# A change to a kernel

A Trainium2 kernel in Tile for eight cores. Each change is traced through the code before it is run; then its result is given, and at the end why.

## The inputs

From the reference program:

~~~python
D_MODEL = 1024
BATCH = 1
SEQ = 1024
DEPTH = 1
N_META = 16
EPS = 1e-6
D_FF = 2816
CHUNK = 64
A_DK = 128
A_DV = 128
A_HEADS = D_MODEL // A_DV
A_CONV = 4
A_WK = A_HEADS * A_DK
A_WV = A_HEADS * A_DV
B_N = 64
B_HEADS = D_MODEL // B_N
B_W = B_HEADS * B_N
W_LORA = 64
AA_LORA = 64
G_LORA = 160
B_GN_EPS = B_N * 1e-5
B_COLS = 3 * B_W + W_LORA + AA_LORA + G_LORA
IN_SIZES = (A_WK, A_WK, A_WV, A_WV, A_HEADS, A_HEADS, B_COLS, D_MODEL, D_MODEL)
IN_TOTAL = sum(IN_SIZES)
kernel_name = "meta_macaron_deltanet_rwkv7_hybrid"
~~~

The reference program's inputs, by name, type and shape, before any split over the cores:

~~~text
x: bfloat16 [1, 1024, 1024]
meta_tokens: bfloat16 [16, 1024]
ffn1_norm: bfloat16 [1, 1024]
ffn1_w_gu: bfloat16 [1, 1024, 5632]
ffn1_w_down: bfloat16 [1, 2816, 1024]
mix_norm: bfloat16 [1, 1024]
w_in: bfloat16 [1, 1024, 9520]
a_conv_w: bfloat16 [1, 4, 3072]
a_log_rate: bfloat16 [1, 8]
a_dt_bias: bfloat16 [1, 8]
a_out_norm: bfloat16 [1, 128]
b_shift_mu: bfloat16 [1, 3360]
b_w0: bfloat16 [1, 1024]
b_w_up: bfloat16 [1, 64, 1024]
b_a0: bfloat16 [1, 1024]
b_a_up: bfloat16 [1, 64, 1024]
b_g_up: bfloat16 [1, 160, 1024]
b_k_k: bfloat16 [1, 1024]
b_k_a: bfloat16 [1, 1024]
b_r_k: bfloat16 [1, 16, 64]
b_ln_gain: bfloat16 [1, 1024]
b_ln_bias: bfloat16 [1, 1024]
w_out: bfloat16 [1, 1024, 1024]
ffn2_norm: bfloat16 [1, 1024]
ffn2_w_gu: bfloat16 [1, 1024, 5632]
ffn2_w_down: bfloat16 [1, 2816, 1024]
final_norm: bfloat16 [1024]
~~~

## The kernel

This version passes the check below. Parts that the changes do not touch are left out, as marked.

~~~python
import math
from contextlib import ExitStack
import concourse.bass as bass
from concourse import mybir
from concourse.kernels.custom_comms import mesh
from concourse.libnrt import TRN2_NUM_CORES_PER_NODE as NODE
from concourse.libnrt import PhysicalAddress, get_dma_mask_from_physical, logical_to_physical_core_id
F = mybir.dt.float32
B = mybir.dt.bfloat16
A = mybir.AluOpType
AF = mybir.ActivationFunctionType
G8 = [list(range(8))]
ALL = ("core_a", "core_b", "hbm")
P = 128
S = 1152
NB = 9
# ... lines 17 to 40 left out
def gather_to_first(tc, cc, dsts, srcs):
# ... lines 42 to 45 left out
    for arm in tc.SwitchCoreId([mybir.EngineType.Pool], n=NODE if tabs[0] == tabs[1] else 4 * NODE):
# ... lines 47 to 49 left out
        for dst, src, sem in zip(dsts, srcs, cc.sems):
            cc.remote_dma(dst[:, rank, :], src, remote_sem=sem, pid=pa.pnc, routing_id=pa.rid, dma_engine_mask=mask)
        if rank == 0:
            inc = sum(bin(m).count("1") for _, to, m in tab.values() if to == phys)
            for dst, sem in zip(dsts, cc.sems):
                cc.wait_inc(sem, inc, acquire=[dst[:]])
# ... lines 56 to 58 left out
def pair_send(tc, cc, transfers, sems):
    tabs = [peers(0), peers(1)]
    for arm in tc.SwitchCoreId([mybir.EngineType.Pool], n=NODE if tabs[0] == tabs[1] else 4 * NODE):
        phys, mask = tabs[arm.node_id_4 & 1][arm.pa.phys]
        pa = PhysicalAddress.from_phys(phys)
        for (dst, src), sem in zip(transfers, sems):
            cc.remote_dma(dst, src, remote_sem=sem, pid=pa.pnc, routing_id=pa.rid, dma_engine_mask=mask)
# ... lines 66 to 68 left out
def kernel(tc, ins, outs):
    nc = tc.nc
    V, ACT, PE, PL, SP = nc.vector, nc.scalar, nc.tensor, nc.gpsimd, nc.sync
    with ExitStack() as top:
# ... lines 73 to 77 left out
        def ps(shape, dt=F, name=None):
            cnt[0] += 1
            return psp.tile(shape, dt, name=name or f"ps{cnt[0]}", tag="ps")
        def copy(i, out, in_):
            if i % 2 == 0:
                ACT.activation(out, in_, AF.Copy)
            else:
                V.tensor_copy(out, in_)
# ... lines 86 to 101 left out
        idb = cst.tile([P, P], B, name="idb")
        ones = cst.tile([P, P], B, name="ones")
        bones = cst.tile([P, P], B, name="bones")
# ... lines 105 to 111 left out
        msk = cst.tile([P, 2, P], B, name="msk")
# ... lines 113 to 126 left out
        NR = 30
# ... lines 128 to 130 left out
        def prow_load(key, n, src, w=P):
# ... lines 132 to 147 left out
        PL.dma_start(out=sc2[:, 0:1], in_=ins["a_log_rate"][0:1, 0:1].to_broadcast([P, 1]))
        PL.dma_start(out=sc2[:, 1:2], in_=ins["a_dt_bias"][0:1, 0:1].to_broadcast([P, 1]))
# ... lines 150 to 154 left out
        def col(key, j=0, n=P):
            if key in ("ffn1_norm", "mix_norm", "ffn2_norm"):
                return pcn[0:n, rows[key] + j : rows[key] + j + 1]
            return pc[0:n, rows[key] + j : rows[key] + j + 1]
# ... lines 159 to 163 left out
        def norm_T(pool, src, gkey, n, out):
            sq = pool.tile([P, 8, n], B, name=f"sq{gkey}")
# ... lines 166 to 176 left out
        def norm_split(pool, src, gkey, n, outs_):
            sq = pool.tile([P, 8, n], B, name=f"sq{gkey}")
# ... lines 179 to 228 left out
        with tc.sbuf_pool(name="f1", bufs=1) as f1:
# ... lines 230 to 293 left out
            with tc.collective(replica_groups=G8, shared_outs=[ev[0][:], ev[1][:], evl[:]], sems=3) as cc:
                sent = [(ev[i][:], u2[:, 4 * i : 4 * i + 4, :]) for i in range(2)] + [(evl[:], lo[:])]
                for (dst, src), sem in zip(sent, cc.sems):
                    cc.remote_dma_broadcast_einops(dst, src, remote_sem=sem, repeat="R p k t -> S p R k t")
                for (dst, _), sem in zip(sent, cc.sems):
                    cc.wait_inc(sem, 16, acquire=[dst])
# ... lines 300 to 320 left out
        merged = cst.tile([P, 1024], B, name="merged")
# ... lines 322 to 333 left out
        with tc.sbuf_pool(name="f2", bufs=1, reuse_waits="tile") as f2:
# ... lines 335 to 375 left out
            for t in fall:
                PL.memset(t[:], 0.0)
            with tc.collective(replica_groups=G8, shared_outs=[t[:] for t in fall], sems=2, alternate_barrier_sems=True) as cc:
                for h in range(2):
                    hs = slice(512 * h, 512 * h + 512)
# ... lines 381 to 386 left out
class Sched:
# ... lines 388 to 390 left out
    def __init__(self):
        self.clock = {"PE": 0.0, "V": 0.0, "ACT": 0.0, "PL": 0.0}
# ... lines 393 to 402 left out
    def rel(self, n=1):
        self.banks = sorted(self.banks + [self.dep] * n)
    def done(self, *names):
        for x in names:
            self.ev.setdefault(x, self.dep)
# ... lines 408 to 418 left out
    def run(self, gens):
        live = []
        for g in gens:
            task = K()
            task.gen, task.want, task.ready = g, 0, 0.0
            live.append(task)
        while live:
            ts = [(self.start(t), t) for t in live]
            ok = [x for x, _ in ts if x is not None]
            assert ok, [(t.gen.__name__, t.want) for t in live]
            m = min(ok) + self.SLACK
            at, task = next((x, t) for x, t in ts if x is not None and x <= m)
            if isinstance(task.want, int):
                del self.banks[: task.want]
                ready = task.ready
                if task.want:
                    ready = at
            else:
                ready = at
            self.ready = self.dep = ready
            self.eng = None
            try:
                task.want = next(task.gen)
                task.ready = self.dep + (self.HOP if self.eng else 0.0)
            except StopIteration:
                live.remove(task)
class Timed:
    def __init__(self, eng, name, sc):
        self._eng, self._name, self._sc = eng, name, sc
    def __getattr__(self, op):
        f = getattr(self._eng, op)
        name, sc = self._name, self._sc
        def call(*a, **kw):
            i = f(*a, **kw)
            n = math.prod(a[0].shape[1:])
# ... lines 454 to 457 left out
            elif name == "PL":
# ... lines 459 to 462 left out
                c = 60 + 0.3 * n
            else:
                psum = any("PSUM" in str(getattr(x, "space", "")) for x in a[1:3])
                c = 65 + n * (1.04 if op == "scalar_tensor_tensor" or psum else 0.52 if op != "tensor_scalar" else 0.28)
            sc.note(name, c)
            return i
        return call
def mix(tc, nc, ins, mx, ps, g):
    sc = Sched()
    V, ACT, PE, PL = (Timed(e, n, sc) for e, n in ((nc.vector, "V"), (nc.scalar, "ACT"), (nc.tensor, "PE"), (nc.gpsimd, "PL")))
    SP = nc.sync
    idb, ones, bones, msk, lvm, rst, sel, onf = (g[k] for k in ("idb", "ones", "bones", "msk", "lvm", "rst", "sel", "onf"))
# ... lines 475 to 481 stand in the diff
        if sc.clock["ACT"] <= sc.clock["V"] + 200:
            ACT.activation(out, in_, AF.Copy)
        else:
            V.tensor_copy(out, in_)
    def tb(name, shape=None):
        return mx.tile(shape or [P, S], B, name=name, tag="b", bufs=NBUF_B)
    def tf(name, shape=None, dt=F):
        return mx.tile(shape or [P, S], dt, name=name, tag="f", bufs=NBUF_F)
    def blk(t, b):
        return t[:, 128 * b : 128 * b + 128]
    def d3(t):
        return t[:].rearrange("p (b t) -> p b t", t=P)
    R64 = slice(64, S)
    X_ = slice(128, S)
    cc = [0]
    def evac(out, in_):
        cc[0] += 1
        copy(cc[0], out, in_)
    phases = {"p": [], "s": [], "r": [], "e": [], "q": []}
    before = {"s": "p", "r": "s", "e": "r", "q": "e"}
    def act(ph, *a, **kw):
        i = ACT.activation(*a, **kw)
        if ph in before:
            for o in phases[before[ph]]:
                nosync(i, o)
        later = list(phases)[list(phases).index(ph) + 1 :]
        assert not any(phases[x] for x in later), (ph, later)
        phases[ph].append(i)
        return i
    def zero64(t, n=P):
        PL.memset(t[0:n, 0:64], 0.0)
    def bcast(m, n, k=NB):
        return m.unsqueeze(1).to_broadcast([P, n, P])
    def chunked(t, cols=R64):
        return t[:, cols].rearrange("p (c t) -> p c t", t=64)
    def proj(m0, mn, put):
        for i in range(3):
            yield 1
            p = ps([P, 384], name=f"pj{m0}_{i}")
            for k in range(8):
                lt = win[:, k, m0 : m0 + mn]
                if i < 2:
                    mm = PE.matmul(p[0:mn, :], lt, ev[k // 4][:, 3 * i : 3 * i + 3, k % 4, 0:128], start=(k == 0), stop=(k == 7))
                else:
                    PE.matmul(p[0:mn, 0:256], lt, ev[k // 4][:, 6:8, k % 4, 0:128], start=(k == 0), stop=(k == 7), skip_group_check=True)
                    PE.matmul(p[0:mn, 256:272], lt, ev[k // 4][:, 0:8, k % 4, 128:130], start=False, stop=(k == 7), skip_group_check=True)
# ... lines 528 to 530 left out
            if i < 2:
                put(p[0:mn, :], slice(128 + 384 * i, 512 + 384 * i))
            else:
                put(p[0:mn, 0:256], slice(896, 1152))
                put(p[0:mn, 256:272], slice(112, 128))
            rel()
    def raw(name, m0):
        t = tb(name)
        PL.memset(t[:, 0:112], 0.0)
        def put(src, cols):
            evac(t[:, cols], src)
        yield from proj(m0, P, put)
        return t
    def diag(name, c, n=P):
        d = mx.tile([P, P], B, name=name, tag="dg", bufs=8)
        V.tensor_scalar(d[0:n, 0:n], idb[0:n, 0:n], c, None, A.mult)
        return d
    def rwkv_proj(nm, m, j):
        rw = yield from raw("raw_" + nm, 128 * m)
        d = tb("d_" + nm)
        (V if nm == "bk" else PL).tensor_tensor(d[:, R64], rw[:, 63 : S - 1], rw[:, R64], A.subtract)
        t = tb("s_" + nm)
        zero64(t)
        V.scalar_tensor_tensor(t[:, R64], d[:, R64], col(f"mu{j}"), rw[:, R64], A.mult, A.add)
        setattr(T, "s_" + nm, t)
        done("s_" + nm)
    def conv(nm, j, rw):
        t = tb("s_" + nm)
        zero64(t)
        dgs = [diag(f"cw{nm}_{i}", col(f"cw{j}", i)) for i in range(4)]
        if nm == "av":
# ... lines 562 to 564 left out
        for c0, cn in GR:
            yield 1
            p = ps([P, 384])
            for i in range(4):
                PE.matmul(p[:, 0:cn], dgs[i][:], rw[:, c0 - 3 + i : c0 - 3 + i + cn], start=(i == 0), stop=(i == 3))
            yield 0
            if nm == "av":
                act("e", t[:, c0 : c0 + cn], p[:, 0:cn], AF.Tanh)
                V.scalar_tensor_tensor(t[:, c0 : c0 + cn], t[:, c0 : c0 + cn], 1.0, p[:, 0:cn], A.add, A.mult)
            else:
                act("s", t[:, c0 : c0 + cn], p[:, 0:cn], AF.Silu)
            rel()
        setattr(T, "s_" + nm, t)
        done("s_" + nm)
    def conv_task(nm, j):
        yield ("raw_" + nm,)
        yield from conv(nm, j, getattr(T, "raw_" + nm))
# ... lines 582 to 584 left out
    def proj_stream():
        yield from proj_a("ak", 1)
        yield from rwkv_proj("bk", 5, 1)
        yield from proj_a("aq", 0)
        yield from rwkv_proj("r", 4, 0)
        yield from proj_a("av", 2)
        yield from rwkv_proj("bv", 6, 2)
        done("proj")
    def gate_stream():
        yield ("proj",)
        for nm, m in (("z", 3), ("ga", 7), ("gb", 8)):
            t = tb("raw_" + nm)
            def put(src, cols, t=t):
                if cols.start >= 128:
                    evac(t[:, cols], src)
            yield from proj(128 * m, P, put)
            setattr(T, "raw_" + nm, t)
        T.ret = g["open_right"]()
        done("gates_raw")
# ... lines 604 to 609 left out
    def shift(rw, key, j, dst, n=P):
# ... lines 611 to 613 left out
        for c0, cn in GR:
# ... lines 615 to 622 left out
    def lora():
# ... lines 624 to 626 left out
        beta = tb("beta")
        rl = tf("rl")
        for j in (1, 0):
            for c0, cn in GR:
                cs = slice(c0, c0 + cn)
# ... lines 632 to 641 left out
        T.beta, T.rl = beta, rl
# ... lines 643 to 649 left out
        for c0, cn in GR:
            cs = slice(c0, c0 + cn)
# ... lines 652 to 654 left out
            p2 = ps([P, 384])
# ... lines 656 to 660 left out
        T.tw, T.ta = tw, ta
        done("lora")
        T.raw_g0, T.raw_g1 = raw_g0, raw_g1
    def glora():
        yield ("R",)
        raw_g0, raw_g1 = T.raw_g0, T.raw_g1
        sg0 = tb("sg0")
        yield from shift(raw_g0, "mu3", 1, lambda p, cs: act("e", sg0[:, cs], p, AF.Tanh, scale=0.5))
        sg1 = tb("sg1")
        PL.memset(sg1[:], 0.0)
        yield from shift(raw_g1, "mu5", 0, lambda p, cs: act("e", sg1[0:32, cs], p[0:32, :], AF.Tanh, scale=0.5), 32)
        V.tensor_scalar(sg0[:, R64], sg0[:, R64], 0.5, 0.5, A.mult, A.add)
        V.tensor_scalar(sg1[0:32, R64], sg1[0:32, R64], 0.5, 0.5, A.mult, A.add)
        gate = tb("gate")
        for c0, cn in GR:
            cs = slice(c0, c0 + cn)
            yield 1
            p = ps([P, 384])
            PE.matmul(p[:, 0:cn], lup[:, 1, :], sg0[:, cs], start=True, stop=False)
            PE.matmul(p[:, 0:cn], lup[:, 2, :], sg1[:, cs], start=False, stop=True)
            yield 0
            evac(gate[:, cs], p[:, 0:cn])
            rel()
        T.gate = gate
        done("gate")
    def inv_norm(src, om, eps_col, scale, cols, name, ph="r"):
        sq = tb(name + "_sq")
        ACT.activation(sq[:, cols], src[:, cols], AF.Square)
        out = tb(name + "_r")
        grs = GR if cols.start == 64 else [(128, 512), (640, 512)]
        for c0, cn in grs:
            yield 1
            p = ps([P, 512])
            PE.matmul(p[:, 0:cn], om, sq[:, c0 : c0 + cn], start=True, stop=True)
            yield 0
            act(ph, out[:, c0 : c0 + cn], p[:, 0:cn], AF.Abs_reciprocal_sqrt, bias=eps_col, scale=scale)
            rel()
        return out
    def tail_exp(cum, name, scale):
        d = tf(name + "_d")
        V.tensor_tensor(chunked(d), chunked(cum)[:, :, 63:64].to_broadcast([P, 17, 64]), chunked(cum), A.subtract)
        e = tb(name + "_e")
        act("e", e[:, R64], d[:, R64], AF.Exp, scale=scale)
        return e
    def prod(name, a, b, eng=None):
        t = tb(name)
        zero64(t)
        (eng or V).tensor_tensor(t[:, R64], a[:, R64], b[:, R64], A.mult)
        return t
    G3 = ((0, 3), (3, 3), (6, 3))
    G5 = ((0, 5), (5, 4))
    def transp(src, name):
        t = tb(name, [P, NB, P])
        for b0, bn in G5:
            yield 1
            p = ps([P, 8, P], B)
            for i in range(bn):
                PE.transpose(p[:, i, :], src(b0 + i), idb[:])
            yield 0
            copy(0, t[:, b0 : b0 + bn, :], p[:, 0:bn, :])
            rel()
        return t
    S_ALL = ("lora", "s_ak", "s_aq")
    nr = []
    def norm_done(x):
        nr.append(x)
        done(x)
        if len(nr) == 3:
            done("R")
    def kk_norm():
        yield S_ALL + ("s_bk",)
        kk = tb("kk")
        zero64(kk)
        V.tensor_scalar(kk[:, R64], T.s_bk[:, R64], col("b_k_k"), None, A.mult)
        kr = yield from inv_norm(kk, bones[:], eps6, 1.0, R64, "kk")
        V.tensor_tensor(kk[:, R64], kk[:, R64], kr[:, R64], A.mult)
        T.kk = kk
        norm_done("kk")
    def dk_norm():
        yield S_ALL
        kr = yield from inv_norm(T.s_ak, ones[:], eps6, 1.0, R64, "dk")
        T.kh = prod("kh", T.s_ak, kr)
        T.kb = prod("kb", T.kh, T.beta)
        norm_done("dk")
    def dq_norm():
        yield S_ALL
        qr = yield from inv_norm(T.s_aq, ones[:], eq6, 128.0, R64, "dq")
        T.qh = prod("qh", T.s_aq, qr)
        norm_done("dq")
    def rwkv_ops():
        yield ("lora",)
        tw = T.tw
        V.tensor_scalar(tw[:, R64], tw[:, R64], 1.0, None, A.add)
        H = tf("H")
        V.tensor_tensor_scan(H[:, R64], rst[:, R64], tw[:, R64], 0.0, A.mult, A.add)
        yield ("R",)
        rG = tb("rG")
        rN = tb("rN")
        act("e", rN[:, R64], H[:, R64], AF.Exp, scale=-C0)
        act("e", rG[:, R64], H[:, R64], AF.Exp, scale=C0)
        rk_, kk = T.s_bk, T.kk
        rT = tail_exp(H, "rT", C0)
        rL = mx.tile([P, 18], F, name="rL")
        act("e", rL[:, 1:18], chunked(H)[:, :, 63], AF.Exp, scale=C0)
        T.rL = rL
        ta = T.ta
        k2 = tb("k2")
        V.tensor_scalar(k2[:, R64], ta[:, R64], hw0[:, 2:3], hw0[:, 3:4], A.mult, A.add)
        V.tensor_tensor(k2[:, R64], k2[:, R64], rk_[:, R64], A.mult)
        yield 0
        bn_ = tb("bn_")
        V.tensor_scalar(bn_[:, R64], ta[:, R64], -0.5, -0.5, A.mult, A.add)
        V.tensor_tensor(bn_[:, R64], bn_[:, R64], kk[:, R64], A.mult)
        yield 0
        AR = tf("AR", [P, NB, 2, P], B)
        PL.memset(AR[:, 0, :, 0:64], 0.0)
        rGp = tb("rGp")
        V.tensor_copy(rGp[:, 65:S], rG[:, 64 : S - 1])
        V.memset(chunked(rGp)[:, :, 0:1], 1.0)
        V.tensor_tensor(AR[:, 0, 0, 64:128], kk[:, 64:128], rGp[:, 64:128], A.mult)
        V.tensor_tensor(AR[:, 1:9, 0, :], d3(kk)[:, 1:9, :], d3(rGp)[:, 1:9, :], A.mult)
        Bt = prod("Bt", bn_, rN)
        yield ("s_r",)
        rr = T.s_r
        V.tensor_tensor(AR[:, 0, 1, 64:128], rr[:, 64:128], rG[:, 64:128], A.mult)
        V.tensor_tensor(AR[:, 1:9, 1, :], d3(rr)[:, 1:9, :], d3(rG)[:, 1:9, :], A.mult)
        T.AR, T.Bt = AR, Bt
        done("AR")
        Kt = prod("Kt", k2, rN)
# ... lines 790 to 845 stand in the diff
        Cc = tf("Cc")
        V.tensor_tensor_scan(Cc[:, R64], rst[:, R64], rl[:, R64], 0.0, A.mult, A.add)
        V.memset(Cc[:, 0:64], 0.0)
        yield 0
        yield 1
        pc_ = ps([P, 16])
        for b in range(NB):
            lo = 64 if b == 0 else 0
            PE.matmul(pc_[lo:128, b : b + 1], Cc[0:1, 128 * b + lo : 128 * b + 128], onf[0:1, 0:1], start=True, stop=True)
        yield 0
        ccol = mx.tile([P, 16], F, name="ccol")
        V.memset(ccol[:, 0:1], 0.0)
        V.tensor_copy(ccol[64:128, 0:1], pc_[64:128, 0:1])
        V.tensor_copy(ccol[:, 1:9], pc_[:, 1:9])
        rel()
        Df = tf("Df")
        for b in range(NB):
            (PL if b % 3 else V).tensor_scalar(blk(Df, b), blk(Cc, b), ccol[:, b : b + 1], 0.0, A.subtract, A.max)
        yield ("R",)
        kh, kb, qh = T.kh, T.kb, T.qh
        Di = tb("Di")
        act("e", Di[:], Df[:], AF.Exp, scale=nrate[:])
        Ds = tb("Ds")
        V.scalar_tensor_tensor(d3(Ds), d3(Di), -1.0, bcast(msk[:, 0, :], NB), A.mult, A.mult)
        V.tensor_tensor(d3(Di), d3(Di), bcast(msk[:, 1, :], NB), A.mult)
        eG = tb("eG")
        act("e", eG[:, R64], Cc[:, R64], AF.Exp, scale=nrate[:])
        eT = tail_exp(Cc, "dT", nrate[:])
# ... lines 874 to 917 stand in the diff
        Y = mx.tile([P, 3, P], B, name=f"Y{h}_{b0}", tag="i", bufs=NBUF_I)
        Cs = [mx.tile([P, 3, P], B, name=f"C{h}_{b0}_{i}", tag="i", bufs=NBUF_I) for i in range(2)]
        def level_mask(li):
            C = Cs[li % 2]
            (V if li == 1 else PL).tensor_tensor(C[:, 0:bn, :], NT, bcast(lvm[:, li, :], bn), A.mult)
            return C
        C = level_mask(1)
        for li in range(1, 6):
            yield 1
            p = ps([P, 4, P], B)
            for i in range(bn):
                PE.transpose(p[:, i, :], XT[:, i, :], idb[:])
            yield 0
            copy(li, X[:, 0:bn, :], p[:, 0:bn, :])
            rel()
# ... lines 933 to 935 left out
            for i in range(bn):
                PE.matmul(p[:, i, :], C[:, i, :], X[:, i, :], start=True, stop=True)
            yield 0
            copy(0, Y[:, 0:bn, :], p[:, 0:bn, :])
            rel()
            yield 1
            p = ps([P, 4, P])
            fold = sc.clock["ACT"] + 500 < sc.clock["V"]
            for i in range(bn):
                PE.matmul(p[:, i, :], Y[:, i, :], XT[:, i, :], start=True, stop=not fold)
                if fold:
                    PE.matmul(p[:, i, :], idb[:], XT[:, i, :], start=False, stop=True)
            yield 0
            if fold:
                ACT.activation(XT, p[:, 0:bn, :], AF.Copy)
            else:
# ... lines 952 to 961 stand in the diff
        act("e", zt[:, X_], T.raw_z[:, X_], AF.Tanh, scale=0.5)
        act("e", T.raw_ga[:, X_], T.raw_ga[:, X_], AF.Tanh, scale=0.5)
        act("e", T.raw_gb[:, X_], T.raw_gb[:, X_], AF.Tanh, scale=0.5)
        yield 0
        PL.tensor_scalar(zt[:, X_], zt[:, X_], 0.5, 0.5, A.mult, A.add)
        PL.tensor_tensor(T.raw_z[:, X_], T.raw_z[:, X_], zt[:, X_], A.mult)
        PL.tensor_scalar(T.raw_ga[:, X_], T.raw_ga[:, X_], 0.5, 0.5, A.mult, A.add)
        PL.tensor_tensor(T.raw_z[:, X_], T.raw_z[:, X_], T.raw_ga[:, X_], A.mult)
# ... lines 970 to 1013 stand in the diff
        PT, Q = getattr(T, tag + "PT"), getattr(T, tag + "Q")
        setattr(T, tag + "X", Xs)
        V.tensor_copy(Xs[:, 2, :], Q[:, 1, :])
        done(f"{tag}X2")
        for c in range(2, 17):
            yield (f"{tag}PQ{c}",)
            yield 1
            p = ps([P, P])
            PE.matmul(p[:], PT[:, c, :], Xs[:, c, :], start=True, stop=True)
            yield 0
# ... lines 1024 to 1044 stand in the diff
            for i in range(2):
                c = 2 * b + i
# ... lines 1047 to 1150 stand in the diff
    w = ins["w_in"]
    offs = [0, 1024, 2048, 3072, 4112, 5136, 6160, 7472, 8496]
    order = [5, 4, 6, 1, 0, 2, 3, 7, 8]
    def wload(dst, n, off):
        nc.sync.dma_start(out=win[:, :, dst : dst + n], in_=w[0, :, off].rearrange("(k p) n -> p k n", p=P))
    wload(1152, 288, slice(7184, 7472))
    wload(1440, 16, slice(4096, 4112))
    for m in order:
        wload(128 * m, 128, bass.ds(pid * 128 + offs[m], 128))
    lup = rp.tile([P, 3, P], B, name="lup")
    nc.vector.memset(lup[:], 0.0)
    nc.sync.dma_start(out=lup[0:64, 0, :], in_=ins["b_w_up"][0, :, :])
    nc.sync.dma_start(out=lup[64:128, 0, :], in_=ins["b_a_up"][0, :, :])
# ... lines 1164 to 1166 left out
~~~

## The check

Each version is built for the chip and then run in the instruction-level simulator with its race detector on. The run must end, and the outputs must be finite and agree with the reference within bounds. A version can fail by a data race, a semaphore race, a deadlock, NaN or inf, wrong values, a read of memory that it has not written, or a refusal by the build. The simulator fills memory that was never written with NaN and refuses most reads of bytes that still belong to an earlier tile. Tile gives a tile its slot at its first write; tiles of one tag take their slots in the order in which the code first writes them, while other ready work may be reordered; a deadlock over slots is found when the kernel is built.

## Change 1, to the kernel above

~~~diff
--- before.py
+++ after.py
@@ -475,7 +475,7 @@
     col, hw0, epsc, nrate, dtb = (g[k] for k in ("col", "hw0", "epsc", "nrate", "dtb"))
     merged, win, lup, ev, evl, nosync = (g[k] for k in ("merged", "win", "lup", "ev", "evl", "nosync"))
     eps6, eq6, epsg = epsc[:, 0:1], epsc[:, 1:2], epsc[:, 2:3]
-    NBUF_B, NBUF_F, NBUF_I = 26, 12, 36
+    NBUF_B, NBUF_F, NBUF_I = 26, 13, 36
     rel, done = sc.rel, sc.done
     T = K()
     def copy(i, out, in_):
@@ -790,56 +790,94 @@
         T.Kt = Kt
         done("Kt")
         yield 0
-        Bh = prod("Bh", bn_, rT, PL)
-        Kh = prod("Kh", k2, rT, PL)
-        T.Bht = yield from transp(lambda b: blk(Bh, b), "Bht")
-        T.Kht = yield from transp(lambda b: blk(Kh, b), "Kht")
-        rkb = tb("rkb")
-        V.tensor_scalar(rkb[:, X_], rr[:, X_], col("b_r_k"), None, A.mult)
-        V.tensor_tensor(rkb[:, X_], rkb[:, X_], k2[:, X_], A.mult)
-        T.rkb = rkb
-        yield ("s_bv",)
-        T.Vt = yield from transp(lambda b: blk(T.s_bv, b), "Vt")
-        RH = tf("RH", [P, NB, 2, P], B)
-        for b0, bn in G5:
-            yield 1
-            p = ps([P, 8, P], B)
-            for i in range(bn):
-                PE.transpose(p[:, i, :], AR[:, b0 + i, 0, :], idb[:])
-            yield 0
-            copy(0, RH[:, b0 : b0 + bn, :, 64:128], p[:, 0:bn, :].rearrange("p b (h c) -> p b h c", h=2))
-            rel()
-        T.RH = RH
-        yield ("MK",)
-        for b0, bn in G3:
-            yield 1
-            p = ps([P, 4, 2, 64])
-            for i in range(bn):
-                for h in range(2):
-                    PE.matmul(p[:, i, h, :], T.MK[h][:, b0 + i, 0, :], T.Vt[:, b0 + i, 64 * h : 64 * h + 64], start=True, stop=True)
-            yield 0
-            copy(0, RH[:, b0 : b0 + bn, :, 0:64], p[:, 0:bn, :, :])
-            rel()
-        done("RH")
-    T.NR, T.MK = {}, {}
-    def rwkv_mats(h, kind):
+        T.Bh = prod("Bh", bn_, rT, PL)
+        T.Kh = prod("Kh", k2, rT, PL)
+        T.k2 = k2
+        done("BK")
+    def shared(name, make):
+        if name not in T.__dict__:
+            setattr(T, name, make())
+        return getattr(T, name)
+    def big(name):
+        return shared(name, lambda: tf(name, [P, NB, 2, P], B))
+    def small(name):
+        return shared(name, lambda: tb(name, [P, NB, P]))
+    def halves(t):
+        return t[:].rearrange("p (b f) n -> p b f n", f=2)
+    def rwkv_mats(h, kind, b0):
         yield ("AR", "Kt")
         hp = slice(64 * h, 64 * h + 64)
-        dst = tf(f"{kind}{h}", [P, NB, 2, P], B)
+        dst = big(f"{kind}{h}")
         lt = T.Bt if kind == "NR" else T.Kt
-        for b0 in range(0, NB, 2):
-            bn = min(2, NB - b0)
+        for b1, bn in ((b0, 2), (b0 + 2, 1)):
             yield 1
             p = ps([P, 2, 2, P])
             for i in range(bn):
-                PE.matmul(p[:, i, :, :], blk(lt[hp, :], b0 + i), T.AR[hp, b0 + i, :, :], start=True, stop=True)
-            yield 0
-            V.tensor_tensor(dst[:, b0 : b0 + bn, :, :], p[:, 0:bn, :, :], msk[:].unsqueeze(1).to_broadcast([P, bn, 2, P]), A.mult)
-            rel()
-        (T.NR if kind == "NR" else T.MK)[h] = dst
-        done(f"{kind}{h}")
-        if kind == "MK" and len(T.MK) == 2:
-            done("MK")
+                PE.matmul(p[:, i, :, :], blk(lt[hp, :], b1 + i), T.AR[hp, b1 + i, :, :], start=True, stop=True)
+            yield 0
+            V.tensor_tensor(dst[:, b1 : b1 + bn, :, :], p[:, 0:bn, :, :], msk[:].unsqueeze(1).to_broadcast([P, bn, 2, P]), A.mult)
+            rel()
+        done(f"{kind}{h}_{b0}")
+    def three(srcs_dsts, b0):
+        yield 1
+        p = ps([P, 8, P], B)
+        for j, (src, _) in enumerate(srcs_dsts):
+            for i in range(3):
+                PE.transpose(p[:, 3 * j + i, :], src(b0 + i), idb[:])
+        yield 0
+        for j, (_, put) in enumerate(srcs_dsts):
+            put(p[:, 3 * j : 3 * j + 3, :])
+        rel()
+    def into(dst, b0):
+        return lambda src: copy(0, dst[:, b0 : b0 + 3, :], src)
+    def rwkv_tr(b0):
+        yield ("BK",)
+        yield from three([(lambda b: blk(T.Bh, b), into(small("Bht"), b0)), (lambda b: blk(T.Kh, b), into(small("Kht"), b0))], b0)
+        yield ("s_bv",)
+        RH = big("RH")
+        def put(src):
+            copy(0, RH[:, b0 : b0 + 3, :, 64:128], src.rearrange("p b (h c) -> p b h c", h=2))
+        yield from three([(lambda b: blk(T.s_bv, b), into(small("Vt"), b0)), (lambda b: T.AR[:, b, 0, :], put)], b0)
+        done(f"tr_{b0}")
+    def rwkv_rh(b0):
+        yield (f"MK0_{b0}", f"MK1_{b0}", f"tr_{b0}")
+        yield 1
+        p = ps([P, 4, 2, 64])
+        for i in range(3):
+            for h in range(2):
+                PE.matmul(p[:, i, h, :], getattr(T, f"MK{h}")[:, b0 + i, 0, :], T.Vt[:, b0 + i, 64 * h : 64 * h + 64], start=True, stop=True)
+        yield 0
+        copy(0, T.RH[:, b0 : b0 + 3, :, 0:64], p[:, 0:3, :, :])
+        rel()
+        done(f"RH_{b0}")
+    def diag_tiles():
+        yield ("BK", "dB")
+        T.rPT = tf("rPT", [P, 18, P], B)
+        T.dPT = tf("dPT", [P, 18, P], B)
+        T.rQ = tf("rQ", [P, 18, P], B)
+        PL.memset(T.rQ[:], 0.0)
+        for c in range(2, 18):
+            PL.tensor_scalar(T.rPT[:, c, :], idb[:], T.rL[:, c : c + 1], None, A.mult)
+            PL.tensor_scalar(T.dPT[:, c, :], idb[:], T.eL[:, c : c + 1], None, A.mult)
+            if c % 5 == 1:
+                yield 0
+        done("diag")
+    def bonus():
+        yield ("BK", "s_bv", "s_r")
+        rkb = tb("rkb")
+        V.tensor_scalar(rkb[:, X_], T.s_r[:, X_], col("b_r_k"), None, A.mult)
+        V.tensor_tensor(rkb[:, X_], rkb[:, X_], T.k2[:, X_], A.mult)
+        bon = tb("bon")
+        for c0 in (128, 640):
+            cs = slice(c0, c0 + 512)
+            yield 1
+            p = ps([P, 512])
+            PE.matmul(p[:], bones[:], rkb[:, cs], start=True, stop=True)
+            yield 0
+            V.tensor_tensor(bon[:, cs], p[:], T.s_bv[:, cs], A.mult)
+            rel()
+        T.bon = bon
+        done("bon")
     def delta_ops():
         yield ("lora",)
         rl = T.rl
@@ -874,44 +912,44 @@
         eL = mx.tile([P, 18], F, name="eL")
         act("e", eL[:, 1:18], chunked(Cc)[:, :, 63], AF.Exp, scale=nrate[:])
         T.eL = eL
-        NT = tb("dNT", [P, NB, P])
-        for b0, bn in G3:
-            yield 1
-            p = ps([P, 4, P])
-            for i in range(bn):
-                PE.matmul(p[:, i, :], blk(kh, b0 + i), blk(kb, b0 + i), start=True, stop=True)
-            yield 0
-            V.tensor_tensor(NT[:, b0 : b0 + bn, :], p[:, 0:bn, :], d3(Ds)[:, b0 : b0 + bn, :], A.mult)
-            rel()
-        T.NTd = NT
-        done("NTd")
-        aT = tb("daT", [P, NB, P])
-        for b0, bn in G3:
-            yield 1
-            p = ps([P, 4, P])
-            for i in range(bn):
-                PE.matmul(p[:, i, :], blk(kh, b0 + i), blk(qh, b0 + i), start=True, stop=True)
-            yield 0
-            V.tensor_tensor(aT[:, b0 : b0 + bn, :], p[:, 0:bn, :], d3(Di)[:, b0 : b0 + bn, :], A.mult)
-            rel()
-        T.aT = aT
+        T.Ds, T.Di = Ds, Di
+        done("dD")
+        yield 0
+        T.kbg = prod("kbg", kb, eG)
+        T.ktl = prod("ktl", kh, eT)
+        T.qg = prod("qg", qh, eG, PL)
+        done("dB")
         yield ("s_av",)
-        vb = prod("vb", T.s_av, T.beta)
-        kbg = prod("kbg", kb, eG)
-        ktl = prod("ktl", kh, eT)
-        T.qg = prod("qg", qh, eG, PL)
-        T.vbt = yield from transp(lambda b: blk(vb, b), "vbt")
-        T.kbt = yield from transp(lambda b: blk(kbg, b), "kbt")
-        T.ktt = yield from transp(lambda b: blk(ktl, b), "ktt")
-        done("dops")
-    T.TT = {}
-    def inv_task(h, b0, bn, nt):
-        yield ((f"NR{h}",) if h < 2 else ("NTd",))
+        T.vb = prod("vb", T.s_av, T.beta)
+        done("dV")
+    def delta_mats(name, lhs, rhs, dec, b0):
+        yield ("dD",)
+        dst = small(name)
+        lt, rt = getattr(T, lhs), getattr(T, rhs)
+        yield 1
+        p = ps([P, 4, P])
+        for i in range(3):
+            PE.matmul(p[:, i, :], blk(lt, b0 + i), blk(rt, b0 + i), start=True, stop=True)
+        yield 0
+        V.tensor_tensor(dst[:, b0 : b0 + 3, :], p[:, 0:3, :], d3(getattr(T, dec))[:, b0 : b0 + 3, :], A.mult)
+        rel()
+        done(f"{name}_{b0}")
+    def delta_tr(b0):
+        yield ("dB",)
+        yield from three([(lambda b: blk(T.kbg, b), into(small("kbt"), b0)), (lambda b: blk(T.ktl, b), into(small("ktt"), b0))], b0)
+        yield ("dV",)
+        yield from three([(lambda b: blk(T.vb, b), into(small("vbt"), b0))], b0)
+        done(f"dtr_{b0}")
+    def inv_task(h, b0):
+        bn = 3
         bs = slice(b0, b0 + bn)
-        NT = nt()[:, bs, :]
-        if h not in T.TT:
-            T.TT[h] = tb(f"TT{h}", [P, NB, P])
-        XT = T.TT[h][:, bs, :]
+        if h < 2:
+            yield (f"NR{h}_{b0}",)
+            NT = getattr(T, f"NR{h}")[:, bs, 0, :]
+        else:
+            yield (f"NTd_{b0}",)
+            NT = T.NTd[:, bs, :]
+        XT = small(f"TT{h}")[:, bs, :]
         V.tensor_tensor(XT, NT, bcast(lvm[:, 0, :], bn), A.mult)
         V.tensor_tensor(XT, XT, bcast(idb[:], bn), A.add)
         X = mx.tile([P, 3, P], B, name=f"X{h}_{b0}", tag="i", bufs=NBUF_I)
@@ -952,10 +990,7 @@
                 V.tensor_tensor(XT, p[:, 0:bn, :], XT, A.add)
             rel()
             C = C2
-        T.n[h] = T.n.get(h, 0) + 1
-        if T.n[h] == 3:
-            done(f"TT{h}")
-    T.n = {}
+        done(f"TT{h}_{b0}")
     def gates():
         yield ("gates_raw", "R", "gate")
         zt = tb("zt")
@@ -970,44 +1005,43 @@
         PL.tensor_scalar(T.raw_gb[:, X_], T.raw_gb[:, X_], 0.5, 0.5, A.mult, A.add)
         PL.tensor_tensor(T.raw_gb[:, X_], T.raw_gb[:, X_], T.gate[:, X_], A.mult)
         done("gates")
-    def rwkv_post():
-        UW = tf("UW", [P, NB, 2, P], B)
-        yield ("TT0", "TT1", "RH")
-        for b0 in range(0, NB, 2):
-            bn = min(2, NB - b0)
+    def rwkv_post(b0):
+        yield (f"TT0_{b0}", f"TT1_{b0}", f"RH_{b0}", "diag")
+        UW = big("UW")
+        for b1, bn in ((b0, 2), (b0 + 2, 1)):
             yield 1
             p = ps([P, 2, 2, P])
             for i in range(bn):
                 for h in range(2):
-                    PE.matmul(p[:, i, h, :], T.TT[h][:, b0 + i, :], T.RH[:, b0 + i, h, :], start=True, stop=True)
-            yield 0
-            copy(0, UW[:, b0 : b0 + bn, :, :], p[:, 0:bn, :, :])
-            rel()
-        T.UW = UW
-        done("UW")
-        T.rPT = tf("rPT", [P, 18, P], B)
-        T.rQ = tf("rQ", [P, 18, P], B)
-        PL.memset(T.rPT[:], 0.0)
-        PL.memset(T.rQ[:], 0.0)
-        for c in range(1, 17):
-            b, hf = c // 2, c % 2
-            tp = slice(64 * hf, 64 * hf + 64)
-            yield 1
-            pP = ps([P, 2, 64])
+                    PE.matmul(p[:, i, h, :], getattr(T, f"TT{h}")[:, b1 + i, :], T.RH[:, b1 + i, h, :], start=True, stop=True)
+            yield 0
+            copy(0, UW[:, b1 : b1 + bn, :, :], p[:, 0:bn, :, :])
+            rel()
+        done(f"UW_{b0}")
+        yield 2
+        pp = [ps([P, 3, 2, 64]) for _ in range(2)]
+        for i in range(3):
+            for hf in range(2):
+                b, c = b0 + i, 2 * (b0 + i) + hf
+                tp = slice(64 * hf, 64 * hf + 64)
+                for h in range(2):
+                    hp = slice(64 * h, 64 * h + 64)
+                    if c > 1:
+                        PE.matmul(pp[hf][hp, i, 0, :], UW[tp, b, h, 64:128], T.Bht[tp, b, hp], start=True, stop=True)
+                    if c > 0:
+                        PE.matmul(pp[hf][hp, i, 1, :], T.Bht[tp, b, hp], UW[tp, b, h, 0:64], start=True, stop=False, skip_group_check=True)
+                        PE.matmul(pp[hf][hp, i, 1, :], T.Kht[tp, b, hp], T.Vt[tp, b, hp], start=False, stop=True, skip_group_check=True)
+        yield 0
+        for hf in range(2):
+            ip = 1 if b0 == 0 else 0
+            iq = 1 if b0 == 0 and hf == 0 else 0
             for h in range(2):
                 hp = slice(64 * h, 64 * h + 64)
-                if c > 1:
-                    PE.matmul(pP[hp, 0, :], UW[tp, b, h, 64:128], T.Bht[tp, b, hp], start=True, stop=True)
-                PE.matmul(pP[hp, 1, :], T.Bht[tp, b, hp], UW[tp, b, h, 0:64], start=True, stop=False, skip_group_check=True)
-                PE.matmul(pP[hp, 1, :], T.Kht[tp, b, hp], T.Vt[tp, b, hp], start=False, stop=True, skip_group_check=True)
-            yield 0
-            for h in range(2):
-                hp = slice(64 * h, 64 * h + 64)
-                if c > 1:
-                    V.scalar_tensor_tensor(T.rPT[hp, c, hp], idb[hp, hp], T.rL[hp, c : c + 1], pP[hp, 0, :], A.mult, A.add)
-                ACT.activation(T.rQ[hp, c, hp], pP[hp, 1, :], AF.Copy)
-            rel()
-            done(f"rPQ{c}")
+                d = halves(T.rPT)[hp, b0 + ip : b0 + 3, hf, hp]
+                V.tensor_tensor(d, pp[hf][hp, ip:3, 0, :], d, A.add)
+                copy(0, halves(T.rQ)[hp, b0 + iq : b0 + 3, hf, hp], pp[hf][hp, iq:3, 1, :])
+        rel(2)
+        done(*[f"rPQ{c}" for c in range(max(1, 2 * b0), 2 * b0 + 6)])
     def chain(tag):
         yield (tag + "PQ1",)
         Xs = tf(tag + "Xs", [P, 18, P], B)
@@ -1024,21 +1058,20 @@
             V.tensor_tensor(Xs[:, c + 1, :], p[:], Q[:, c, :], A.add)
             rel()
             done(f"{tag}X{c + 1}")
-    def rwkv_out():
-        yield ("UW",)
-        RW = tb("RW")
-        for q in range(2):
-            yield 1
-            p = ps([P, 4, P])
-            for i in range(4):
-                b = 1 + 4 * q + i
-                for h in range(2):
-                    PE.matmul(p[64 * h : 64 * h + 64, i, :], T.UW[:, b, h, 64:128], T.NR[h][:, b, 1, :], start=True, stop=True)
-            yield 0
-            V.tensor_tensor(d3(RW)[:, 1 + 4 * q : 5 + 4 * q, :], p[:], T.AR[:, 1 + 4 * q : 5 + 4 * q, 1, :], A.add)
-            rel()
-        y = tb("y")
-        for b in range(1, 9):
+    def rwkv_out(b0):
+        yield (f"UW_{b0}",)
+        RW, y = shared("RW", lambda: tb("RW")), shared("y", lambda: tb("y"))
+        b1 = max(b0, 1)
+        bn = b0 + 3 - b1
+        yield 1
+        p = ps([P, 4, P])
+        for i in range(bn):
+            for h in range(2):
+                PE.matmul(p[64 * h : 64 * h + 64, i, :], T.UW[:, b1 + i, h, 64:128], getattr(T, f"NR{h}")[:, b1 + i, 1, :], start=True, stop=True)
+        yield 0
+        V.tensor_tensor(d3(RW)[:, b1 : b1 + bn, :], p[:, 0:bn, :], T.AR[:, b1 : b1 + bn, 1, :], A.add)
+        rel()
+        for b in range(b1, b1 + bn):
             yield (f"rX{2 * b + 1}",)
             yield 1
             p = ps([P, P])
@@ -1047,104 +1080,120 @@
                 PE.matmul(p[:, 64 * i : 64 * i + 64], T.rX[:, c, :], RW[:, 64 * c : 64 * c + 64], start=(i == 0), stop=False, skip_group_check=True)
             for h in range(2):
                 hp = slice(64 * h, 64 * h + 64)
-                PE.matmul(p[hp, :], T.UW[:, b, h, 0:64], T.NR[h][:, b, 1, :], start=False, stop=False, skip_group_check=True)
-                PE.matmul(p[hp, :], T.Vt[:, b, hp], T.MK[h][:, b, 1, :], start=False, stop=True, skip_group_check=True)
+                PE.matmul(p[hp, :], T.UW[:, b, h, 0:64], getattr(T, f"NR{h}")[:, b, 1, :], start=False, stop=False, skip_group_check=True)
+                PE.matmul(p[hp, :], T.Vt[:, b, hp], getattr(T, f"MK{h}")[:, b, 1, :], start=False, stop=True, skip_group_check=True)
             yield 0
             copy(0, blk(y, b), p[:])
             rel()
-        yc = tb("yc")
-        bon = tb("bon")
-        for c0, cn in ((128, 512), (640, 512)):
-            cs = slice(c0, c0 + cn)
+        done(f"y_{b0}")
+    E_ALL = ("dD", "dB", "dV", "BK", "gates", "bon")
+    def rwkv_half(hf):
+        yield (("y_0", "y_3") if hf == 0 else ("y_3", "y_6")) + E_ALL
+        cs = slice(128 + 512 * hf, 640 + 512 * hf)
+        y, yc, sq, yr = T.y, shared("yc", lambda: tb("yc")), shared("ysq", lambda: tb("ysq")), shared("yr", lambda: tb("yr"))
+        yield 1
+        p = ps([P, 512])
+        PE.matmul(p[:], bones[:], y[:, cs], start=True, stop=True)
+        yield 0
+        V.scalar_tensor_tensor(yc[:, cs], p[:], -1.0 / 64, y[:, cs], A.mult, A.add)
+        rel()
+        ACT.activation(sq[:, cs], yc[:, cs], AF.Square)
+        yield 1
+        p = ps([P, 512])
+        PE.matmul(p[:], bones[:], sq[:, cs], start=True, stop=True)
+        yield 0
+        act("q", yr[:, cs], p[:], AF.Abs_reciprocal_sqrt, bias=epsg, scale=1.0 / 64)
+        rel()
+        V.tensor_tensor(yc[:, cs], yc[:, cs], yr[:, cs], A.mult)
+        V.tensor_scalar(yc[:, cs], yc[:, cs], col("b_ln_gain"), col("b_ln_bias"), A.mult, A.add)
+        V.tensor_tensor(yc[:, cs], yc[:, cs], T.bon[:, cs], A.add)
+        V.tensor_tensor(yc[:, cs], yc[:, cs], T.raw_gb[:, cs], A.mult)
+        done(f"yo{hf}")
+    def delta_post(b0):
+        yield (f"TT2_{b0}", f"dtr_{b0}", "diag")
+        U, W = small("dU"), small("dW")
+        for rhs, dst in ((T.vbt, U), (T.kbt, W)):
+            yield 1
+            p = ps([P, 4, P])
+            for i in range(3):
+                PE.matmul(p[:, i, :], T.TT2[:, b0 + i, :], rhs[:, b0 + i, :], start=True, stop=True)
+            yield 0
+            copy(0, dst[:, b0 : b0 + 3, :], p[:, 0:3, :])
+            rel()
+        done(f"dUW_{b0}")
+        dQ = shared("dQ", lambda: tf("dQ", [P, 18, P], B))
+        for kind in range(2):
             yield 2
-            p = ps([P, 512])
-            PE.matmul(p[:], bones[:], y[:, cs], start=True, stop=True)
-            p2 = ps([P, 512])
-            PE.matmul(p2[:], bones[:], T.rkb[:, cs], start=True, stop=True)
-            yield 0
-            V.scalar_tensor_tensor(yc[:, cs], p[:], -1.0 / 64, y[:, cs], A.mult, A.add)
-            V.tensor_tensor(bon[:, cs], p2[:], T.s_bv[:, cs], A.mult)
+            pp = [ps([P, 4, P]) for _ in range(2)]
+            for i in range(3):
+                for hf in range(2):
+                    b, c = b0 + i, 2 * (b0 + i) + hf
+                    tp = slice(64 * hf, 64 * hf + 64)
+                    if kind == 0 and c > 1:
+                        PE.matmul(pp[hf][:, i, :], W[tp, b, :], T.ktt[tp, b, :], start=True, stop=True)
+                    if kind == 1 and c > 0:
+                        PE.matmul(pp[hf][:, i, :], T.ktt[tp, b, :], U[tp, b, :], start=True, stop=True)
+            yield 0
+            for hf in range(2):
+                i0 = 1 if b0 == 0 and (kind == 0 or hf == 0) else 0
+                if kind == 0:
+                    d = halves(T.dPT)[:, b0 + i0 : b0 + 3, hf, :]
+                    V.tensor_tensor(d, d, pp[hf][:, i0:3, :], A.subtract)
+                else:
+                    copy(0, halves(dQ)[:, b0 + i0 : b0 + 3, hf, :], pp[hf][:, i0:3, :])
             rel(2)
-        yield ("dops", "gates", "AR", "s_av")
-        yr = yield from inv_norm(yc, bones[:], epsg, 1.0 / 64, X_, "y", "q")
-        V.tensor_tensor(yc[:, X_], yc[:, X_], yr[:, X_], A.mult)
-        V.tensor_scalar(yc[:, X_], yc[:, X_], col("b_ln_gain"), col("b_ln_bias"), A.mult, A.add)
-        V.tensor_tensor(yc[:, X_], yc[:, X_], bon[:, X_], A.add)
-        yield ("gates",)
-        V.tensor_tensor(yc[:, X_], yc[:, X_], T.raw_gb[:, X_], A.mult)
-        T.yo = yc
-        done("yo")
-    def delta_post():
-        yield ("TT2", "dops")
-        U = tb("dU", [P, NB, P])
-        W = tb("dW", [P, NB, P])
-        TT = T.TT[2]
-        for b0, bn in G3:
-            for rhs, dst in ((T.vbt, U), (T.kbt, W)):
-                yield 1
-                p = ps([P, 4, P])
-                for i in range(bn):
-                    PE.matmul(p[:, i, :], TT[:, b0 + i, :], rhs[:, b0 + i, :], start=True, stop=True)
-                yield 0
-                evac(dst[:, b0 : b0 + bn, :], p[:, 0:bn, :])
-                rel()
-        T.U, T.W = U, W
-        done("dUW")
-        T.dPT = tf("dPT", [P, 18, P], B)
-        T.dQ = tf("dQ", [P, 18, P], B)
-        for c in range(1, 17):
-            b, hf = c // 2, c % 2
-            tp = slice(64 * hf, 64 * hf + 64)
-            yield 1
-            pP = ps([P, 2, P])
-            if c > 1:
-                PE.matmul(pP[:, 0, :], W[tp, b, :], T.ktt[tp, b, :], start=True, stop=True)
-            PE.matmul(pP[:, 1, :], T.ktt[tp, b, :], U[tp, b, :], start=True, stop=True)
-            yield 0
-            if c > 1:
-                V.scalar_tensor_tensor(T.dPT[:, c, :], idb[:], T.eL[:, c : c + 1], pP[:, 0, :], A.mult, A.subtract)
-            ACT.activation(T.dQ[:, c, :], pP[:, 1, :], AF.Copy)
-            rel()
-            done(f"dPQ{c}")
-    def delta_out():
-        yield ("dUW",)
-        QW = tb("QW")
-        for q in range(2):
-            yield 1
-            p = ps([P, 4, P])
-            for i in range(4):
-                b = 1 + 4 * q + i
-                PE.matmul(p[:, i, :], T.W[:, b, :], T.aT[:, b, :], start=True, stop=True)
-            yield 0
-            V.tensor_tensor(d3(QW)[:, 1 + 4 * q : 5 + 4 * q, :], d3(T.qg)[:, 1 + 4 * q : 5 + 4 * q, :], p[:], A.subtract)
-            rel()
-        o = tb("o")
-        for b in range(1, 9):
+        done(*[f"dPQ{c}" for c in range(max(1, 2 * b0), 2 * b0 + 6)])
+    def delta_out(b0):
+        yield (f"dUW_{b0}", f"aT_{b0}")
+        QW, o = shared("QW", lambda: tb("QW")), shared("o", lambda: tb("o"))
+        b1 = max(b0, 1)
+        bn = b0 + 3 - b1
+        yield 1
+        p = ps([P, 4, P])
+        for i in range(bn):
+            PE.matmul(p[:, i, :], T.dW[:, b1 + i, :], T.aT[:, b1 + i, :], start=True, stop=True)
+        yield 0
+        V.tensor_tensor(d3(QW)[:, b1 : b1 + bn, :], d3(T.qg)[:, b1 : b1 + bn, :], p[:, 0:bn, :], A.subtract)
+        rel()
+        for b in range(b1, b1 + bn):
             yield (f"dX{2 * b + 1}",)
             yield 1
             p = ps([P, P])
             for i in range(2):
                 c = 2 * b + i
                 PE.matmul(p[:, 64 * i : 64 * i + 64], T.dX[:, c, :], QW[:, 64 * c : 64 * c + 64], start=(i == 0), stop=False, skip_group_check=True)
-            PE.matmul(p[:], T.U[:, b, :], T.aT[:, b, :], start=False, stop=True, skip_group_check=True)
+            PE.matmul(p[:], T.dU[:, b, :], T.aT[:, b, :], start=False, stop=True, skip_group_check=True)
             yield 0
             copy(0, blk(o, b), p[:])
             rel()
-        yield ("dops", "gates", "AR", "s_av")
-        orr = yield from inv_norm(o, ones[:], eps6, 1.0 / 128, X_, "o", "q")
-        V.tensor_tensor(o[:, X_], o[:, X_], orr[:, X_], A.mult)
-        yield ("gates",)
-        V.scalar_tensor_tensor(o[:, X_], o[:, X_], col("a_out_norm"), T.raw_z[:, X_], A.mult, A.mult)
-        yield ("yo",)
-        V.tensor_tensor(merged[:], o[:, X_], T.yo[:, X_], A.add)
-    nts = [lambda: T.NR[0][:, :, 0, :], lambda: T.NR[1][:, :, 0, :], lambda: T.NTd[:]]
-    sc.run(
-        [lora(), conv_task("ak", 1), kk_norm(), dk_norm(), conv_task("aq", 0), dq_norm()]
-        + [chain("r"), chain("d"), rwkv_ops(), delta_ops(), conv_task("av", 2), rwkv_mats(0, "NR"), rwkv_mats(1, "NR")]
-        + [proj_stream()]
-        + [inv_task(h, b0, bn, nts[h]) for b0, bn in G3 for h in (0, 1, 2)]
-        + [rwkv_mats(0, "MK"), rwkv_mats(1, "MK"), rwkv_post(), delta_post(), rwkv_out(), delta_out(), glora(), gates(), gate_stream()]
-    )
+        done(f"o_{b0}")
+    def delta_half(hf):
+        yield (("o_0", "o_3") if hf == 0 else ("o_3", "o_6")) + E_ALL
+        cs = slice(128 + 512 * hf, 640 + 512 * hf)
+        o, sq, orr = T.o, shared("osq", lambda: tb("osq")), shared("orr", lambda: tb("orr"))
+        ACT.activation(sq[:, cs], o[:, cs], AF.Square)
+        yield 1
+        p = ps([P, 512])
+        PE.matmul(p[:], ones[:], sq[:, cs], start=True, stop=True)
+        yield 0
+        act("q", orr[:, cs], p[:], AF.Abs_reciprocal_sqrt, bias=eps6, scale=1.0 / 128)
+        rel()
+        V.tensor_tensor(o[:, cs], o[:, cs], orr[:, cs], A.mult)
+        V.scalar_tensor_tensor(o[:, cs], o[:, cs], col("a_out_norm"), T.raw_z[:, cs], A.mult, A.mult)
+        yield (f"yo{hf}",)
+        V.tensor_tensor(merged[:, 512 * hf : 512 * hf + 512], o[:, cs], T.yc[:, cs], A.add)
+    tasks = [lora(), conv_task("ak", 1), kk_norm(), dk_norm(), conv_task("aq", 0), dq_norm()]
+    tasks += [chain("r"), chain("d"), rwkv_ops(), delta_ops(), conv_task("av", 2), proj_stream()]
+    for b0 in (0, 3, 6):
+        tasks += [delta_mats("NTd", "kh", "kb", "Ds", b0), rwkv_mats(0, "NR", b0), rwkv_mats(1, "NR", b0)]
+        tasks += [inv_task(0, b0), inv_task(1, b0), inv_task(2, b0), rwkv_mats(0, "MK", b0), rwkv_mats(1, "MK", b0)]
+        tasks += [rwkv_tr(b0), rwkv_rh(b0), rwkv_post(b0), delta_tr(b0), delta_post(b0), delta_mats("aT", "kh", "qh", "Di", b0)]
+        tasks += [rwkv_out(b0), delta_out(b0)]
+        if b0 == 0:
+            tasks += [diag_tiles()]
+        else:
+            tasks += [rwkv_half(b0 // 3 - 1), delta_half(b0 // 3 - 1)]
+    sc.run(tasks + [glora(), bonus(), gates(), gate_stream()])
     return T.ret
 def load_win(nc, ins, rp, pid):
     win = rp.tile([P, 8, 1456], B, name="win")
~~~

### Trace

1. The hunks in order.
   - `NBUF_F` goes from 12 to 13. The "b" tag stays at 26 and the "i" tag at 36.
   - `rwkv_ops` ends at `done("BK")`. The transposes, `RH` and `rkb` move to `rwkv_tr`, `rwkv_rh` and `bonus`.
   - `shared`, `big` and `small` create tiles on `T` at first call.
   - `rwkv_mats` now works in groups `b0` = 0, 3, 6, and `inv_task` waits for and signals events per group.
   - `diag_tiles` prefills `rPT` and `dPT` and zeroes `rQ`.
   - `delta_ops` signals `dD`, `dB`, `dV`; `delta_mats` and `delta_tr` take its matmuls and transposes.
   - `rwkv_post` and `delta_post` use two PSUM tiles, one per `hf`.
   - The output and normalisation tasks split into groups and halves, and the task list is rebuilt.

2. Event names. `delta_mats` emits `NTd_0`, `NTd_3`, `NTd_6` and the same three for `aT`; `inv_task(2, b0)` and `delta_out` wait for exactly these. `rwkv_mats` emits `NR0_0`, `MK1_6` and so on, matching `inv_task` and `rwkv_rh`. The `rPQ` range gives 1..5, 6..11, 12..17 for the three groups, and `chain` needs 1..16. `rwkv_out` at b=8 waits for `rX17`, which the chain emits at c=16. `rwkv_half(0)` covers columns 128..639, blocks 1..4, from `y_0` (1, 2) and `y_3` (3, 4, 5). Half 1 covers blocks 5..8. No wait lacks its producer, and no cycle appears among the names.

3. Could `rPT` be read unwritten now that its memset is gone? `PL.tensor_scalar(T.rPT[:, c, :], idb[:], T.rL[:, c : c + 1], None, A.mult)` runs for c=2..17 over all 128 columns, so the off-diagonal head blocks receive zeros. `rL[:, 1:18]` is written from 17 chunks (1088/64), so c=17 has a scale. The chain begins at c=2, and the update for `b0` = 0 uses `ip = 1`, also c=2. Slots 0 and 1 stay unwritten and unread. `eL` has the same range. Closed, because `rwkv_post` and `delta_post` both wait for `diag`.

4. `rQ` and `dQ`. For `b0` = 0, hf=0, `iq = 1` skips c=0, whose matmuls are skipped as well. For hf=1, `iq = 0` reads c=1, which passed `c > 0`. At `b0` = 6 the last entries are c=16, 17, both computed. For `dQ`, kind 1 hf=1 starts at c=1, which `V.tensor_copy(Xs[:, 2, :], Q[:, 1, :])` needs. For kind 0, `i0 = 1` in both halves avoids the unwritten c=0 and c=1 areas. `rQ` is memset whole, so its off-diagonal blocks are finite.

5. Can two row tiles write one bank at once? In `rwkv_post`, `tp` selects rows 0..63 or 64..127, and the output goes to `pp[hf]`. Each row tile therefore has its own tile, 3*2*64*4 = 1536 bytes, one bank. `delta_post` does the same with 4*128*4 = 2048 bytes. The Trainium skill (PSUM page) warns that different row tiles may not write one bank at the same time; the `hf` split separates exactly those.

6. Accumulation within `pp[hf]`. For one (i, h) the order is the P matmul with start, then the Q matmul with `start=True, stop=False`, then the Q matmul with `start=False`. A start clears written bits over the bank and the written quadrants, as the Trainium skill (PSUM page) states. Between the two Q matmuls no other instruction of this loop writes that bank, and the other h lies in other quadrants. Earlier results lose bits, not data, and receive no later addition. The sums survive.

7. `three` uses `[P, 8, P]` in bf16, 2048 bytes, and at most index 5. Its sources have valid first halves: `Bh`, `Kh`, `kbg`, `ktl`, `vb` come through `prod` with `zero64`; `s_bv` has `zero64`; `AR[:, 0, :, 0:64]` is memset. `RH` columns 64..127 come from `rwkv_tr` and 0..63 from `rwkv_rh`, and `RH_{b0}` follows both through `tr_{b0}`.

8. Operand legality. `V.tensor_tensor(d, pp[hf][hp, ip:3, 0, :], d, A.add)` has one PSUM input, and both inputs start at the same partition. The Pool instructions in `diag_tiles` take SBUF operands only. In `bonus`, `bon` takes one PSUM and one SBUF input. No operand breaks a rule of its engine.

9. Activation phase order. A "q" activation must follow every "e" one, or the assert fires. The "e" users are `rwkv_ops` (before `BK`), `delta_ops` (before `dB`), conv av (before `s_av`, hence `dV`), `glora` (before `gate`) and `gates`. `E_ALL` names `dD`, `dB`, `dV`, `BK`, `gates`, `bon`, so both halves come after all of them.

10. Slots of tag "f", 4608 bytes each. Long-lived: `AR`, `NR0`, `NR1`, `MK0`, `MK1`, `RH`, `UW`, `rPT`, `dPT`, `rQ`, `dQ`, `rXs`, `dXs`, that is 13. The printed transients are `rl`, `H`, `rT_d`, `Cc`, `Df`, `dT_d`. Could one overlap all 13? `rPT`, `dPT`, `rQ` come after `BK` and `dB`, by which time every transient has had its last read; `UW`, `dQ` and the chains come after `diag`. Before that point there are at most `AR`, four matrices and `RH`, plus six transients, 12 in all. The new constant 13 is exactly enough.

11. Slots of tag "b", 26. Sources such as `Bh`, `Kh`, `kbg`, `ktl`, `vb`, `Ds`, `Di`, `Bt`, `Kt`, `kh`, `kb`, `qh` now live until group 6 has read them, while `Bht`, `Kht`, `Vt`, `NTd`, `aT`, three `TT` and three delta transposes are opened at group 0. Adding `qg`, `s_bv`, `s_r`, `k2` to the 12 sources gives 16, and 11 results make 27 if all overlap. Must they? `NTd` for group 6 needs only `dD`, like group 0, so `kb` and `Ds` can be spent before `vbt` opens; `aT` similarly spends `kh`, `qh`, `Di`. The emission order follows the `Sched` clocks, whose `start` and `SLACK` lines are left out, so the peak cannot be formed. This remains an open risk.

12. Tag "i": nine inversions at four tiles each make 36, equal to `NBUF_I`. The "f" growth is 4608 bytes; the SBUF total cannot be formed from printed lines.

13. Rounding. `dPT` holds `idb*eL` rounded to bf16 before the subtraction, one extra rounding of the diagonal, comparable with the rounding of the stored result. That should not dominate the error.

14. Weighing. Data flow, PSUM grouping, phase order and "f" slots all close. The riskiest new access is the grouped update of `rPT` from `pp[hf]`, closed by `yield (f"TT0_{b0}", f"TT1_{b0}", f"RH_{b0}", "diag")` and the per-`hf` tiles. The remaining doubt is a slot deadlock in "b", which is possible but not shown. The forecast is a pass.

Verdict before the run: it passes the check (chance of passing: 66 in 100).

### Result

The version passed the check.

## Why change 1 passed

A near version read memory that it had not written, or went out of bounds:

~~~text
concourse.bass_interp.WorkerFailure: Worker process crashed during simulation: 1 (exit code 1), 2 (exit code 1), 3 (exit code 1), 4 (exit code 1), 5 (exit code 1), 6 (exit code 1), 7 (exit code 1), 8 (exit code 1)
Worker 1 raised RuntimeError: Attempt to read data for sbuf tensor rPT_1754 (id: 169) accessed memory that's potentially conflicting with
- tw_1183 (line 489, id: 83)
~~~

From that version to this one:

~~~diff
--- before.py
+++ after.py
@@ -857,5 +857,5 @@
         T.rQ = tf("rQ", [P, 18, P], B)
         PL.memset(T.rQ[:], 0.0)
-        for c in range(2, 17):
+        for c in range(2, 18):
             PL.tensor_scalar(T.rPT[:, c, :], idb[:], T.rL[:, c : c + 1], None, A.mult)
             PL.tensor_scalar(T.dPT[:, c, :], idb[:], T.eL[:, c : c + 1], None, A.mult)
~~~

The easiest place to break is the new read-modify-write of the prefilled tiles. In `rwkv_post(6)`, `d = halves(T.rPT)[hp, b0 + ip : b0 + 3, hf, hp]` covers blocks 6, 7 and 8. For `hf` = 1 these are slots 13, 15 and 17, and `V.tensor_tensor(d, pp[hf][hp, ip:3, 0, :], d, A.add)` reads each before writing it. `rPT` has no memset now, so the only earlier writer is the loop in `diag_tiles`. `range(2, 18)` writes slots 2 to 17, and the wait on "diag" puts that before the update.

The near version stopped at `range(2, 17)`, leaving slot 17 unwritten. Its message says the read of `rPT_1754` conflicts with `tw_1183`, so those bytes still counted as the earlier tile's. The message names no instruction; in the printed code only that add reads slot 17 of `rPT`. `dPT` has the same gap in `delta_post(6)`.

The rule comes from the check: the simulator refuses most reads of bytes that still belong to an earlier tile, and the read by this add is one of them. The chain uses `PT` only for slots 2 to 16, so slot 17's value goes nowhere; what the near version does on a chip is not run. The kernel before the change cleared `rPT` whole, and its per-chunk update only wrote, up to slot 16.

The trace in hindsight. The forecast was right. Step 3 decided it: it quotes the fill, counts slots 2 to 17, checks that `rL` has a scale for slot 17, and orders it by "diag". It tests the low end of the update against the fill but never says that the group at 6 reads slot 17, and step 14 credits the wait and the per-`hf` tiles, not the loop bound. Step 10 miscounts: the message gives `tw_1183` to line 489, the `return` of `tf`, so `tw` is an "f" tile too, and "six transients, 12 in all" left it out; that bound was not shown, and it is the pass that rules out a deadlock there. The pass settles the "b" slot deadlock left open in step 11, whose 27 against 26 assumed total overlap; that step rested on the left-out `start` and `SLACK` lines. It also settles the rounding in step 13, which was a guess, and the SBUF total that step 12 could not form.

To carry over. When per-slot writes become a grouped in-place add over a slice, check that the prefill reaches both ends of that slice, including a last slot that no later step uses.
